# A change to a kernel

A Trainium2 kernel in raw Bass. Each change is traced through the code before it is run; then its result is given, and at the end why.

## The inputs

From the reference program:

~~~python
D_MODEL = 1024
BATCH = 1
SEQ = 1024
DEPTH = 1
GRID_W = 64
CTX_LEN = 256
N_MIXERS = 4
D_MIX = D_MODEL
D_GROUP = D_MIX // N_MIXERS
CHUNK = 64
SHORT_CONV = 3
N_DIR = 2
EPS = 1e-6
N_MOD = 6
GLA_HEADS = 4
GLA_DK = D_GROUP // (2 * GLA_HEADS)
GLA_DV = D_GROUP // GLA_HEADS
GLA_RANK = 16
GLA_TAU = 16.0
HY_ORDER = 2
HY_EMB = 33
HY_BANDS = (HY_EMB - 1) // 2
HY_FILTER_HIDDEN = 64
HY_DECAY_TARGET = 1e-2
HY_FAST_DECAY = 0.3
HY_SLOW_DECAY = 1.5
MB_HEADS = 4
MB_HEADDIM = D_GROUP // MB_HEADS
MB_STATE = 128
MB_GROUPS = 2
MB_CONV_CH = D_GROUP + 2 * MB_GROUPS * MB_STATE
DN_HEADS = 4
DN_DK = D_GROUP // DN_HEADS
DN_DV = D_GROUP // DN_HEADS
N_EXPERTS = 16
EC_CAPACITY = 2
D_EXPERT = 1024
GLA_COLS = 2 * GLA_HEADS * GLA_DK + 2 * D_GROUP + N_DIR * GLA_RANK
HY_COLS = (HY_ORDER + 1) * D_GROUP
MB_COLS = D_GROUP + MB_CONV_CH + N_DIR * MB_HEADS
DN_COLS = 4 * D_GROUP + 2 * N_DIR * DN_HEADS
D_IN_PROJ = GLA_COLS + HY_COLS + MB_COLS + DN_COLS
F32 = jnp.float32
~~~

The reference program's inputs, by name, type and shape:

~~~text
x: float32 [1, 1024, 1024]
c: float32 [1, 1024]
ctx: float32 [1, 256, 1024]
c_ctx: float32 [1024]
w_mod: float32 [1, 1024, 6144]
b_mod: float32 [1, 6144]
norm_g: float32 [1, 4, 1024]
w_in: float32 [1, 1024, 3640]
w_out: float32 [1, 1024, 1024]
gla_w2: float32 [1, 2, 16, 128]
gla_b: float32 [1, 2, 128]
gla_norm: float32 [1, 256]
hy_conv_w: float32 [1, 3, 768]
hy_conv_b: float32 [1, 768]
hy_w1: float32 [1, 33, 64]
hy_b1: float32 [1, 64]
hy_w2: float32 [1, 64, 64]
hy_b2: float32 [1, 64]
hy_w3: float32 [1, 64, 64]
hy_b3: float32 [1, 64]
hy_w4: float32 [1, 64, 1024]
hy_freq: float32 [1, 3, 64]
hy_d: float32 [1, 2, 256]
mb_conv_w: float32 [1, 3, 768]
mb_conv_b: float32 [1, 768]
mb_a_log: float32 [1, 2, 4]
mb_dt_bias: float32 [1, 2, 4]
mb_d: float32 [1, 4]
mb_norm: float32 [1, 256]
dn_conv_w: float32 [1, 3, 768]
dn_a_log: float32 [1, 2, 4]
dn_dt_bias: float32 [1, 2, 4]
dn_norm: float32 [1, 256]
moe_router: float32 [1, 1024, 16]
moe_w_gate: float32 [1, 16, 1024, 1024]
moe_w_up: float32 [1, 16, 1024, 1024]
moe_w_down: float32 [1, 16, 1024, 1024]
~~~

## The kernel

This version passes the check below. Parts that the changes do not touch are left out, as marked.

~~~python
import math
from collections import namedtuple
from contextlib import contextmanager
import numpy as np
import concourse.bass as bass
from concourse import mybir
F32 = mybir.dt.float32
F32R = mybir.dt.float32r
U32 = mybir.dt.uint32
ACT = mybir.ActivationFunctionType
ALU = mybir.AluOpType
AX = mybir.AxisListType
P = 128
D = 1024
# ... lines 15 to 32 left out
NE = 16
# ... lines 34 to 74 left out
        offs, at = {}, 0
# ... lines 76 to 81 left out
HT = HALF // P
# ... lines 83 to 108 left out
    def __init__(self, nc, at, end=SBUF_END):
        self.nc, self.at, self.end = nc, at, end
# ... lines 111 to 126 left out
def Stage(nc, name, sems):
    if len(SPENT) > SPENT_MAX:
        nc.clear_and_free_semaphores(list(SPENT))
        nc.all_engine_barrier()
        SPENT.clear()
    named = {}
    for n in sems.split():
        n, _, ring = n.partition("*")
        got = [nc.alloc_semaphore(f"{name}_{n}{i}") for i in range(int(ring or 1))]
        SPENT.extend(got)
        named[n] = got if ring else got[0]
    with nc.Block() as block:
        yield namedtuple("Signals", ["block", *named])(block, *named.values())
# ... lines 140 to 142 left out
def modulate(nc, S, A):
    with Stage(nc, "mod", f"cond silu_c tabs params rows_in padded x_in*{XB} w_in*8 ss rt xs_done tr evac_a evac_v prod "
                          "row_a row_v cols_done pcols_t m1 chain") as s:
# ... lines 146 to 243 left out
        def _(dve):
            ch = Chain(dve, s.chain)
# ... lines 246 to 292 left out
        def _(pe):
# ... lines 294 to 304 left out
            for i in range(8):
                pe.wait_ge(s.w_in[i], 16)
                j = i // 4
                for n in range(2):
                    for kk in range(PIECE_K):
                        k = PIECE_K * (i % 4) + kk
                        g = 32 * (k % 4)
                        last = nc.tensor.matmul(S.ps[g:g + 32, 2 + 2 * j + n, :], pad[:, k, :],
                                                wm[i][:, kk, n * 512:(n + 1) * 512], start=(k < 4), stop=(k >= 4),
# ... lines 314 to 332 left out
def project_conv(nc, S, A, name, blocks, plan, ctx=True, side=None):
# ... lines 334 to 336 left out
    lat = [not ctx or bool(b.get("latents")) for b in blocks]
    mine = [[c for c in range(NC) if not (lat[i] and chunks[c][0] < CTX)] for i in range(len(blocks))]
    base = [sum(len(m) for m in mine[:i]) for i in range(len(blocks) + 1)]
    lo = [LAT_AT if x else CTX_AT for x in lat]
    with Stage(nc, name, "zeroed prod evac centre conv_ch conv_done tok_t tok_e cm_done "
# ... lines 342 to 345 left out
        NB = len(blocks)
        toks = [i for i, b in enumerate(blocks) if b["tok"] is not None]
        groups = {i: ((2, 6), (6, 10)) if lat[i] else ((0, 2), (2, 6), (6, 10)) for i in toks}
        turned = {i: sum(len(groups[j]) for j in toks if j < i) for i in toks}
# ... lines 350 to 353 left out
        def dst(i):
            return blocks[i]["cm"] if blocks[i]["cm"] is not None else out[i % 2][:, :]
        @s.block.gpsimd
        def _(pool):
# ... lines 358 to 361 left out
            last.then_inc(s.zeroed, 1)
        def to_tokens(pe, i):
            b = blocks[i]
# ... lines 365 to 379 left out
        def _(pe):
            pe.wait_ge(S.w_ready, S.w_count)
            for i, b in enumerate(blocks):
                for c in mine[i]:
                    t0, n = chunks[c]
                    if i >= 2 and base[i - 2] + sum(x <= c for x in mine[i - 2]):
                        pe.wait_ge(s.evac, base[i - 2] + sum(x <= c for x in mine[i - 2]))
# ... lines 387 to 390 left out
                if i >= 1 and blocks[i - 1]["tok"] is not None:
# ... lines 392 to 394 left out
            if blocks[NB - 1]["tok"] is not None:
                to_tokens(pe, NB - 1)
        @s.block.scalar
        def _(act):
            act.wait_ge(s.zeroed, 1)
            def finish(i):
                b = blocks[i]
                act.wait_ge(s.conv_done, i + 1)
                if i >= 2 and blocks[i - 2]["tok"] is not None and blocks[i - 2]["cm"] is None:
# ... lines 404 to 410 left out
            for i, b in enumerate(blocks):
# ... lines 412 to 442 left out
        def _(dve):
            ch = Chain(dve, s.conv_ch)
            def copy_tokens(i):
                b = blocks[i]
                for g, (t0, t1) in enumerate(groups[i]):
# ... lines 448 to 451 left out
                    nc.vector.tensor_copy(b["tok"][:, t0 - a0:t1 - a0, :], src[:, :, b.get("sub", 0):P]
                                          ).then_inc(s.tok_e, 1)
            for i, b in enumerate(blocks):
                if i >= 1 and blocks[i - 1]["tok"] is not None:
# ... lines 456 to 466 left out
            if blocks[NB - 1]["tok"] is not None:
# ... lines 468 to 483 left out
def head_norm(nc, S, name, o, gate, norm_w, gate_first, block0, plan, colmajor, extra=None, loads=None):
    with Stage(nc, name, "sil weighed sq red rt chain tr cp") as s:
# ... lines 486 to 488 left out
        st = plan.take(name + "_stat", [P, 3, n])
# ... lines 490 to 495 left out
        def _(act):
# ... lines 497 to 500 left out
            for i in range(4):
                act.wait_ge(s.tr, i + 1)
                kb, half = i // 2, i % 2
                if colmajor:
                    d = S.yT[:, block0 + kb, :].rearrange("p (r w) -> p w r", w=GRID_W)
                    d = d[:, half * 32:half * 32 + 32, :]
                    src = S.ps[:, i % 2, :].rearrange("p (w r) -> p w r", r=GRID_H)
                else:
                    d = S.yT[:, block0 + kb, half * 512:half * 512 + 512]
# ... lines 510 to 512 left out
        def _(dve):
            ch = Chain(dve, s.chain)
# ... lines 515 to 536 left out
        def _(pe):
            pe.wait_ge(s.sq, 1)
            for i in range(4):
                kb, half = i // 2, i % 2
                if i >= 2:
                    pe.wait_ge(s.cp, i - 1)
                for t in range(4):
                    last = nc.tensor.transpose(S.ps[:, i % 2, t * P:(t + 1) * P],
                                               o[:, half * 4 + t, kb * P:(kb + 1) * P], S.t("ident"))
# ... lines 546 to 550 left out
def gla(nc, S, A):
    plan = Plan(nc, S.stage_at)
    v = plan.take("gla_v", [P, T, DG])
    og = plan.take("gla_og", [P, LT, DG])
# ... lines 555 to 564 left out
    with Stage(nc, "gla_p", "tabs ones w2 w2_in prod evac tp tp_out z e1 e2 abs_done chain wm_in*4 mod_in g_one added "
# ... lines 566 to 577 left out
        for t in range(T):
            jobs.append((t, 256, 512 if t >= CT else 256))
            dsts.append([(v[:, t, :], 0, DG)] + ([(og[:, t - CT, :], DG, DG)] if t >= CT else []))
        @s.block.sync
        def _(sp):
# ... lines 583 to 600 left out
            sp.dma_start(A["rows"], mrow[:, 0, :]).then_inc(s.rows_st, 16)
# ... lines 602 to 652 left out
        def _(act):
# ... lines 654 to 676 left out
            rows = S.ps[:, 6:8, 0:320].rearrange("p b (t c) -> p b t c", c=64)
            nc.scalar.activation(S.dn_raw[:, :, :].rearrange("p (b t) c -> p b t c", b=2), rows[:, :, :, 32:48], ACT.Copy)
            dtf = S.dt[:, :, :, :].rearrange("p (b t) d h -> p b t (d h)", b=2)
            nc.scalar.activation(dtf, rows[:, :, :, 0:8], ACT.Copy).then_inc(s.g_out, 1)
# ... lines 681 to 689 left out
        def _(dve):
            ch = Chain(dve, s.chain)
# ... lines 692 to 715 left out
    plan.at = mark
    with Stage(nc, "gla_s", "cum exps prep_v prep_p attn masked o kv s_use s_ch o_out chain") as s:
# ... lines 718 to 727 left out
        U = units()
        N = len(U)
# ... lines 730 to 733 left out
        def _(pe):
            for n in range(N + 2):
                if n < N:
# ... lines 737 to 743 left out
                if 1 <= n <= N:
# ... lines 745 to 773 left out
        def _(act):
            for n in range(N):
# ... lines 776 to 787 left out
        def _(pool):
            for n in range(N):
# ... lines 790 to 800 left out
        def _(dve):
            ch = Chain(dve, s.chain)
# ... lines 803 to 838 left out
            for n in range(N + 3):
                if NX <= n - 3:
                    take(n - 3)
                if NX <= n < N:
                    prep(n)
                if 1 <= n <= N:
# ... lines 845 to 847 left out
    plan.at = mark
    head_norm(nc, S, "gla_n", o, og, S.gla_norm, False, 0, plan, False)
# ... lines 850 to 907 left out
def mamba(nc, S, A):
# ... lines 909 to 922 left out
    blocks = []
    for b in range(6):
        cm = None if b < 2 else (bT if b < 4 else cT)[:, b % 2, :]
        tok = (xt if b < 2 else bt)[:, :, (b % 2) * P:(b % 2 + 1) * P] if b < 4 else None
        blocks.append(dict(col=256 + b * P, tap=24 + b, step=6, bias=42 + b, silu=True, colmajor=True, cm=cm, tok=tok,
                           latents=b >= 4))
    for b in range(2):
        blocks.append(dict(col=b * P, tap=66, step=1, bias=None, silu=False, colmajor=True, cm=None,
                           tok=z[:, :, b * P:(b + 1) * P], latents=True))
    project_conv(nc, S, A, "mb_c", blocks, Plan(nc, small), side=gates)
    plan.at = mark
    with Stage(nc, "mb_s", "rows rel seg cb at xdt xde y y_out st s_new chain") as s:
# ... lines 935 to 940 left out
        U = units()
        N = len(U)
# ... lines 943 to 946 left out
        def _(pe):
            for n in range(N + 2):
                if NX <= n < N:
# ... lines 950 to 957 left out
                    last.then_inc(s.rows, 1)
# ... lines 959 to 962 left out
                if 1 <= n <= N:
# ... lines 964 to 988 left out
        def _(act):
            for n in range(NX, N):
                act.wait_ge(s.rel, n + 1 - NX)
                nc.scalar.activation(sg[n % 2][:, :, :], sg[n % 2][:, :, :], ACT.Exp).then_inc(s.seg, 1)
        @s.block.gpsimd
        def _(pool):
            for n in range(N):
                _, st, d, t = U[n]
                if n >= NX + 3:
                    pool.wait_ge(s.y, n - 2 - NX)
                if n >= 3:
                    pool.wait_ge(s.st, n - 2)
                nc.gpsimd.tensor_tensor(xd[n % 3][:, :].rearrange("p (h v) -> p h v", v=HV),
                                        xt[:, t, :].rearrange("p (h v) -> p h v", v=HV),
                                        dt[:, t, d, :].unsqueeze(2).to_broadcast([P, HEADS, HV]), ALU.mult
                                        ).then_inc(s.xdt, 1)
                pool.wait_ge(s.xdt, n + 1)
                nc.gpsimd.tensor_tensor(xe[n % 3][:, :].rearrange("p (h v) -> p h v", v=HV),
                                        xd[n % 3][:, :].rearrange("p (h v) -> p h v", v=HV),
                                        eu[:, 1, d, t * HEADS:(t + 1) * HEADS].unsqueeze(2).to_broadcast([P, HEADS, HV]),
                                        ALU.mult).then_inc(s.xde, 1)
        @s.block.vector
        def _(dve):
            ch = Chain(dve, s.chain)
            for d in range(2):
                ch(nc.vector.memset(St[d][:, :], 0.0))
            def front(n):
                _, st, d, t = U[n]
                dve.wait_ge(s.rows, n + 1 - NX)
                if n >= NX + 2:
                    dve.wait_ge(s.at, n - 1 - NX)
                for h in range(HEADS):
                    c = t * HEADS + h
                    last = nc.vector.scalar_tensor_tensor(sg[n % 2][:, h, :], S.ps[:, n % 2, h * P:(h + 1) * P],
                                                          cu[:, 0, d, c:c + 1], S.t("neg_" + "fb"[d]),
                                                          ALU.subtract, ALU.add)
                last.then_inc(s.rel, 1)
            def scores(n):
                dve.wait_ge(s.seg, n + 1 - NX)
                dve.wait_ge(s.cb, n + 1 - NX)
                if n >= NX + 2:
                    dve.wait_ge(s.y, n - 1 - NX)
                nc.vector.tensor_tensor(am[n % 2][:, :, :].rearrange("p (g r) c -> p g r c", g=2),
                                        sg[n % 2][:, :, :].rearrange("p (g r) c -> p g r c", g=2),
                                        S.ps[:, 2 + n % 2, 0:DG].rearrange("p (g c) -> p g c", g=2).unsqueeze(2)
                                        .to_broadcast([P, 2, 2, P]), ALU.mult).then_inc(s.at, 1)
            def tail(m):
                _, st, d, t = U[m]
                cols = slice(t * HEADS, (t + 1) * HEADS)
                if m >= NX:
                    dve.wait_ge(s.y, m + 1 - NX)
                    ch(nc.vector.tensor_tensor(yo[m % 2][:, :].rearrange("p (h v) -> p h v", v=HV),
                                               S.ps[:, 4 + m % 2, DG:2 * DG].rearrange("p (h v) -> p h v", v=HV),
                                               eu[:, 0, d, cols].unsqueeze(2).to_broadcast([P, HEADS, HV]), ALU.mult))
                    if not st < T - st + 1:
                        dve.wait_ge(s.y_out, 2 * (T + 1 - st) + (1 - d) + 1 - NX)
                        ch(nc.vector.tensor_tensor(yo[m % 2][:, :], yo[m % 2][:, :], o[:, t - CT, :], ALU.add))
                    nc.vector.tensor_tensor(o[:, t - CT, :], yo[m % 2][:, :], S.ps[:, 4 + m % 2, 0:DG], ALU.add
                                            ).then_inc(s.y_out, 1)
                sd = St[d][:, :].rearrange("p (h v) -> p h v", v=HV)
                ch(nc.vector.tensor_tensor(sd, sd, eu[:, 2, d, cols].unsqueeze(2).to_broadcast([P, HEADS, HV]), ALU.mult))
                dve.wait_ge(s.st, m + 1)
                nc.vector.tensor_tensor(St[d][:, :], St[d][:, :], S.ps[:, 6 + m % 2, 0:DG], ALU.add
                                        ).then_inc(s.s_new, 1)
            for n in range(N + 3):
                if n >= 3:
                    tail(n - 3)
                if NX <= n - 1 < N:
                    scores(n - 1)
                if NX <= n < N:
                    front(n)
    plan.at = mark
    def skip(dve, ch):
        xl = xt[:, CT:T, :]
        for h in range(HEADS):
            hs = slice(h * HV, (h + 1) * HV)
            ch(nc.vector.scalar_tensor_tensor(o[:, :, hs], xl[:, :, hs], S.mb_d[:, h:h + 1], o[:, :, hs],
# ... lines 1066 to 1072 stand in the diff
    return x[:, t, d, :].unsqueeze(2).to_broadcast([P, HEADS, HV])
def deltanet(nc, S, A):
    plan = Plan(nc, S.stage_at)
    vt = plan.take("dn_v", [P, T, DG])
    kt = plan.take("dn_k", [P, T, DG])
    o = plan.take("dn_o", [P, LT, DG])
    work_at = plan.at
    kT = plan.take("dn_kT", [P, 2, TOK])
    qT = plan.take("dn_qT", [P, 2, SEQ])
    og = plan.take("dn_og", [P, LT, DG])
    ga = plan.take("dn_g", [P, T, 2, HEADS])
    be = plan.take("dn_beta", [P, T, 2, HEADS])
    bec = plan.take("dn_beta_cum", [P, T, 2, HEADS])
    cu = plan.take("dn_cum", [P, 3, 2, T * HEADS])
    eu = plan.take("dn_cum_exp", [P, 3, 2, T * HEADS])
    dec = plan.take("dn_state_decay", [P, 2, T, 2])
    mark = plan.at
    qt = nc.alloc_sbuf_tensor_at("dn_q", [P, LT, DG], F32, offset=work_at - LT * DG * 4)
    blocks = []
    for b in range(6):
        tok = (qt, kt, vt)[b // 2][:, :, (b % 2) * P:(b % 2 + 1) * P]
        blocks.append(dict(col=b * P, tap=48 + b, step=6, bias=None, silu=True, colmajor=False, cm=None, tok=tok,
                           latents=b < 2))
    project_conv(nc, S, A, "dn_c", blocks, Plan(nc, work_at))
    gates_and_norms(nc, S, A, qt, kt, qT, kT, S.dn_raw, ga, be, bec, cu, eu, dec, og, Plan(nc, mark))
    low = Plan(nc, S.yT_at + 2 * SEQ * 4)
    bl = low.take("dn_block_l", [P, DB, DB])
    bd = low.take("dn_block_inv", [P, DB, DB])
    low = Plan(nc, S.yT_at + 6 * SEQ * 4, S.hT_at)
    bu = low.take("dn_block_u", [P, DB, DB])
    btmp = low.take("dn_block_tmp", [P, DB * DB])
    ring = Plan(nc, S.stage_at - KD * WCOLS * 4, S.stage_at)
    MT, AT, B1, B2 = [[ring.take(f"dn_{n}{i}", [P, HEADS, P]) for i in range(4)] for n in ("mT", "attnT", "diag", "diagT")]
    mt_in = [nc.alloc_semaphore(f"dn_mt_in{i}") for i in range(4)]
    bd_in = [nc.alloc_semaphore(f"dn_bd_in{i}") for i in range(4)]
    at_in = [nc.alloc_semaphore(f"dn_at_in{i}") for i in range(4)]
    ma_st = [nc.alloc_semaphore(f"dn_ma_st{i}") for i in range(DN_RING)]
    g_in = nc.alloc_semaphore("dn_gather")
# ... lines 1111 to 1121 stand in the diff
            q = blocks_at(st, d) + 4 * h
            ap = bass.AP(tensor=A["dn_ma"].tensor, offset=n * P * 1024 + h * P,
# ... lines 1124 to 1148 stand in the diff
            sp.dma_start(B1[i][c, :, c], ap).then_inc(bd_in[i], 16)
    def load_mt(sp, st):
        for d in range(2):
            i = 2 * d + st % 2
            sp.dma_start(flat(MT[i]), A["dn_ma"][2 * st + d, :, 0:512]).then_inc(mt_in[i], 16)
    def load_attn(sp, st):
        for d in range(2):
            i = 2 * d + st % 2
            sp.dma_start(flat(AT[i]), A["dn_ma"][2 * st + d, :, 512:1024]).then_inc(at_in[i], 16)
    def clear(ops, ch):
        ch(ops.memset(bd[:, :, :], 0.0))
        return ops.memset(bd[:, :, :].rearrange("q r c -> q (r c)")[:, 0:DB * DB:DB + 1], 1.0)
    def take_blocks(ops):
        ops.tensor_copy(bl[64:P, :, :], bu[64:P, :, :])
        return ops.tensor_copy(bl[0:64, :, :], bu[0:64, :, :].rearrange("q r c -> q c r"))
    def substitute(ops, ch):
        for j in range(DB - 1):
            i, c = DB - 1 - j, j + 1
            t = btmp[:, 0:i * c].rearrange("q (i c) -> q i c", c=c)
            ch(ops.tensor_tensor(t, bl[:, j + 1:DB, j:j + 1].to_broadcast([P, i, c]),
                                 bd[:, j:j + 1, 0:c].to_broadcast([P, i, c]), ALU.mult))
            last = ops.tensor_tensor(bd[:, j + 1:DB, 0:c], bd[:, j + 1:DB, 0:c], t, ALU.subtract)
            if j < DB - 2:
                ch(last)
        return last
    plan = Plan(nc, mark)
    with Stage(nc, "dn_a", "r_in*5 e0 e kb kb_v kbt kbc kbc_a em em_v kk qk mt at og og_out zeroed cleared taken sub d_st chain pchain") as s:
        R = [plan.take(f"dn_rel{i}", [P, HEADS, P]) for i in range(5)]
        Kb = [plan.take(f"dn_k_beta{i}", [P, DG]) for i in range(2)]
        KbT = [plan.take(f"dn_k_betaT{i}", [P, 2, P]) for i in range(2)]
        MA = [plan.take(f"dn_ma{i}", [P, 2, HEADS, P]) for i in range(DN_RING)]
        def load(eng, n):
            _, st, d, t = U[n]
            rows = A["dn_cum"][(d * T + t) * HEADS:(d * T + t + 1) * HEADS, :].rearrange("h c -> (h c)")
            eng.dma_start(flat(R[n % 5]), rows.partition_broadcast(P)).then_inc(s.r_in[n % 5], 16)
        @s.block.sync
        def _(sp):
            def store(n):
                b = n % DN_RING
                sp.wait_ge(s.mt, n + 1)
                if n < NX:
                    sp.dma_start(A["dn_ma"][n, :, 0:512], MA[b][:, 0, :, :].rearrange("p h c -> p (h c)")
                                 ).then_inc(ma_st[b], 16)
                    return
                sp.wait_ge(s.at, lat(n))
                sp.dma_start(A["dn_ma"][n], MA[b][:, :, :, :].rearrange("p a h c -> p (a h c)")).then_inc(ma_st[b], 16)
            def blocks(n):
                sp.wait_ge(s.mt, n + 1)
# ... lines 1197 to 1213 stand in the diff
            for st in range(2):
                load_mt(sp, st)
            sp.wait_ge(s.taken, 1)
            collect(sp, 1)
# ... lines 1218 to 1226 stand in the diff
                if n < HEAD + 2:
                    pe.wait_ge(s.kb, n + 1)
                else:
                    pe.wait_ge(s.kb_v, n - HEAD - 1)
                if n >= 1:
                    if n - 1 < HEAD:
                        pe.wait_ge(s.kbc, n)
                    else:
                        pe.wait_ge(s.kbc_a, n - HEAD)
                for p in range(2):
                    last = nc.tensor.transpose(S.ps[:, 6, p * P:(p + 1) * P], Kb[n % 2][:, p * P:(p + 1) * P], S.t("ident"))
                last.then_inc(s.kbt, 1)
            def gate(t):
                if t > OG_AHEAD:
                    pe.wait_ge(s.og_out, t - OG_AHEAD)
                for k in range(KD):
                    last = nc.tensor.matmul(S.ps[:, 7, 0:DG], S.hT[:, k, (CT + t) * P:(CT + t + 1) * P],
                                            S.w[:, k, 768:768 + DG], start=(k == 0), stop=(k == KD - 1))
                last.then_inc(s.og, 1)
            gate(OG_AHEAD)
            turn(0)
            for n in range(N):
                _, st, d, t = U[n]
                ts_ = slice(t * P, (t + 1) * P)
                if n < HEAD:
                    pe.wait_ge(s.kbc, n + 1)
                else:
                    pe.wait_ge(s.kbc_a, n + 1 - HEAD)
                if n >= 2:
                    pe.wait_ge(s.mt, n - 1)
                for h in range(HEADS):
                    r = slice((h % 2) * HV, (h % 2 + 1) * HV)
                    last = nc.tensor.matmul(S.ps[:, 2 * (n % 2) + h % 2, h // 2 * P:(h // 2 + 1) * P], kT[r, h // 2, ts_],
                                            KbT[n % 2][r, h // 2, :], start=True, stop=True)
                last.then_inc(s.kk, 1)
                if n + 1 < N:
                    turn(n + 1)
                if HEAD <= n < HEAD + LT - OG_AHEAD - 1:
                    gate(n - HEAD + OG_AHEAD + 1)
                if n >= NX:
                    m = n - NX
                    if m >= 1:
                        pe.wait_ge(s.at, m)
                    tl = slice((t - CT) * P, (t - CT + 1) * P)
                    for h in range(HEADS):
                        r = slice((h % 2) * HV, (h % 2 + 1) * HV)
                        last = nc.tensor.matmul(S.ps[:, 4 + h % 2, h // 2 * P:(h // 2 + 1) * P], kT[r, h // 2, ts_],
                                                qT[r, h // 2, tl], start=True, stop=True)
                    last.then_inc(s.qk, 1)
        @s.block.scalar
        def _(act):
            for n in range(N):
                _, st, d, t = U[n]
                act.wait_ge(s.r_in[n % 5], 16 * (n // 5 + 1))
                for h in range(HEADS):
                    c = t * HEADS + h
                    last = nc.scalar.activation(R[n % 5][:, h, :], R[n % 5][:, h, :], ACT.Relu,
                                                bias=cu[:, 0, d, c:c + 1], scale=-1.0)
                last.then_inc(s.e0, 1)
                act.wait_ge(s.e0, n + 1)
                nc.scalar.activation(flat(R[n % 5]), flat(R[n % 5]), ACT.Exp, scale=-1.0).then_inc(s.e, 1)
                if n >= HEAD:
                    act.wait_ge(s.kbt, n + 1)
                    nc.scalar.activation(KbT[n % 2][:, :, :].rearrange("p a c -> p (a c)"), S.ps[:, 6, 0:DG], ACT.Copy
                                         ).then_inc(s.kbc_a, 1)
                for g in range(OG_AHEAD, LT):
                    if n == (0 if g == OG_AHEAD else HEAD + g - OG_AHEAD):
                        act.wait_ge(s.og, g - OG_AHEAD + 1)
                        nc.scalar.activation(og[:, g, :], S.ps[:, 7, 0:DG], ACT.Copy).then_inc(s.og_out, 1)
                if 2 <= n < N - 3:
                    act.wait_ge(s.mt, n - 1)
                    if n - 2 >= HEAD:
                        act.wait_ge(s.em_v, n - 2 - HEAD + 1)
                    elif n - 2 >= NX:
                        act.wait_ge(s.em, lat(n - 2))
                    load(nc.scalar, n + 3)
        @s.block.gpsimd
        def _(pool):
            pc = Chain(pool, s.pchain)
            def scaled(n):
                _, st, d, t = U[n]
                if n >= 2:
                    pool.wait_ge(s.kbt, n - 1)
                heads = lambda x: x.rearrange("p (h v) -> p h v", v=HV)
                nc.gpsimd.tensor_tensor(heads(Kb[n % 2][:, :]), heads(kt[:, t, :]), row_cols(be, t, d), ALU.mult
                                        ).then_inc(s.kb, 1)
            scaled(0)
            scaled(1)
            clear(nc.gpsimd, pc).then_inc(s.cleared, 1)
            for n in range(HEAD):
                _, st, d, t = U[n]
                scaled(n + 2)
                if n >= NX:
                    pool.wait_ge(s.e, n + 1)
                    if n >= DN_RING:
                        pool.wait_ge(ma_st[n % DN_RING], stored(n % DN_RING, n))
                    tri = S.t("tri_" + "fb"[d]).unsqueeze(1).to_broadcast([P, HEADS, P])
                    nc.gpsimd.tensor_tensor(MA[n % DN_RING][:, 1, :, :], R[n % 5][:, :, :], tri, ALU.mult).then_inc(s.em, 1)
            pool.wait_ge(s.em, HEAD - NX)
            pool.wait_ge(g_in, gathered(0))
            take_blocks(nc.gpsimd).then_inc(s.taken, 1)
            pool.wait_ge(s.taken, 1)
            pool.wait_ge(s.cleared, 1)
            substitute(nc.gpsimd, pc).then_inc(s.sub, 1)
        @s.block.vector
        def _(dve):
            by_row = lambda x: x.rearrange("p (a r) c -> p r a c", r=2)
            pairs = lambda b: S.ps[:, b:b + 2, 0:2 * P].rearrange("p r (a c) -> p r a c", c=P)
            def turned(n):
                dve.wait_ge(s.kbt, n + 1)
                nc.vector.tensor_copy(KbT[n % 2][:, :, :].rearrange("p a c -> p (a c)"), S.ps[:, 6, 0:DG]).then_inc(s.kbc, 1)
            def scaled(n):
                _, st, d, t = U[n]
                dve.wait_ge(s.kbt, n - 1)
                heads = lambda x: x.rearrange("p (h v) -> p h v", v=HV)
                nc.vector.tensor_tensor(heads(Kb[n % 2][:, :]), heads(kt[:, t, :]), row_cols(be, t, d), ALU.mult
                                        ).then_inc(s.kb_v, 1)
            def products(n):
                dve.wait_ge(s.e, n + 1)
                dve.wait_ge(s.kk, n + 1)
                if n >= DN_RING:
                    dve.wait_ge(ma_st[n % DN_RING], stored(n % DN_RING, n))
                nc.vector.tensor_tensor(by_row(MA[n % DN_RING][:, 0, :, :]), by_row(R[n % 5][:, :, :]), pairs(2 * (n % 2)), ALU.mult
                                        ).then_inc(s.mt, 1)
                if n >= NX:
                    m = n - NX
                    if n < HEAD:
                        dve.wait_ge(s.em, m + 1)
                    else:
                        tri = S.t("tri_" + "fb"[U[n][2]]).unsqueeze(1).to_broadcast([P, HEADS, P])
                        nc.vector.tensor_tensor(MA[n % DN_RING][:, 1, :, :], R[n % 5][:, :, :], tri, ALU.mult
                                                ).then_inc(s.em_v, 1)
                        dve.wait_ge(s.em_v, n - HEAD + 1)
                    dve.wait_ge(s.qk, m + 1)
                    nc.vector.tensor_tensor(by_row(MA[n % DN_RING][:, 1, :, :]), by_row(MA[n % DN_RING][:, 1, :, :]), pairs(4), ALU.mult
                                            ).then_inc(s.at, 1)
            turned(0)
            for n in range(HEAD):
                if n + 1 < HEAD:
                    turned(n + 1)
                products(n)
            for n in range(HEAD, N):
                if n + 2 < N:
                    scaled(n + 2)
                products(n)
                if n == HEAD + LT - OG_AHEAD:
                    dve.wait_ge(s.og_out, LT - OG_AHEAD)
                    for x in B1:
                        last = nc.vector.memset(x[:, :, :], 0.0)
                    last.then_inc(s.zeroed, 1)
    plan = Plan(nc, mark)
    with Stage(nc, "dn_s", "p5 p_sb pd tb dt rhs y yc z zc dz x tr wt ws vn qo ke kv s_new av o_out zero taken sub d_st chain "
                           "pchain") as s:
        Pm = [plan.take(f"dn_p{d}", [P, HEADS, P]) for d in range(2)]
        DT = [plan.take(f"dn_invT{d}", [P, HEADS, P]) for d in range(2)]
        rhs = [plan.take(f"dn_rhs{d}", [P, HEADS, 2, HV]) for d in range(2)]
        St = [plan.take(f"dn_state{d}", [P, DG]) for d in range(2)]
        Y = [plan.take(f"dn_uw{d}", [P, 2, HEADS, HV]) for d in range(2)]
        Z = plan.take("dn_z", [P, HEADS, P])
        wT = [plan.take(f"dn_wT{d}", [P, 2, P]) for d in range(2)]
        vn = [plan.take(f"dn_vnew{d}", [P, DG]) for d in range(2)]
        ke = [plan.take(f"dn_kend{d}", [P, DG]) for d in range(2)]
        oq = [plan.take(f"dn_oq{d}", [P, DG]) for d in range(2)]
        top, bot = slice(0, HV), slice(HV, P)
        early, late = (top, bot), (bot, top)
        def unit(st, d):
            return 2 * st + d, ORDER["fb"[d]][st], 4 * d, 2 * d + st % 2
        @s.block.sync
# ... lines 1395 to 1407 stand in the diff
                sp.wait_ge(s.z, 2 * st - 2)
                for d in range(2):
                    load_blocks(sp, st, d)
                load_mt(sp, st)
                if st >= 4:
                    sp.wait_ge(s.av, 2 * st - 2 - NX)
                load_attn(sp, st)
        @s.block.gpsimd
        def _(pool):
            pc = Chain(pool, s.pchain)
            for g in (1, 2):
                if g > 1:
                    pool.wait_ge(s.d_st, 16 * (g - 1))
                pc(clear(nc.gpsimd, pc))
                pool.wait_ge(g_in, gathered(g))
                take_blocks(nc.gpsimd).then_inc(s.taken, 1)
                pool.wait_ge(s.taken, g)
                substitute(nc.gpsimd, pc).then_inc(s.sub, 1)
        @s.block.tensor
        def _(pe):
            def p5(st, d):
                n, t, b, i = unit(st, d)
                pe.wait_ge(mt_in[i], 16 * (st // 2 + 1))
                if d == 0:
                    pe.wait_ge(bd_in[i], 64 * (st // 2 + 1))
                else:
                    pe.wait_ge(s.tb, n + 1)
                if st:
                    pe.wait_ge(s.zc, n - 1)
                D = (B1, B2)[d][i]
                for h in range(HEADS):
                    last = nc.tensor.matmul(S.ps[:, b, h * P:(h + 1) * P], MT[i][:, h, :], D[:, h, :],
                                            start=True, stop=True)
                last.then_inc(s.p5, 1)
            def pd(st, d):
                n, t, b, i = unit(st, d)
                pe.wait_ge(s.p_sb, n + 1)
                pe.wait_ge(s.tb, n + 1)
                if st:
                    pe.wait_ge(s.wt, n - 1)
                D = (B2, B1)[d][i]
                for h in range(HEADS):
                    last = nc.tensor.matmul(S.ps[:, b + 1, h * P:(h + 1) * P], Pm[d][:, h, :], D[:, h, :],
                                            start=True, stop=True)
                last.then_inc(s.pd, 1)
            def y(st, d):
                n, t, b, i = unit(st, d)
                pe.wait_ge(s.dt, n + 1)
                pe.wait_ge(s.rhs, n + 1)
                for h in range(HEADS):
                    last = nc.tensor.matmul(S.ps[:, b + 1, h * P:(h + 1) * P], DT[d][:, h, :],
                                            rhs[d][:, h, :, :].rearrange("p a c -> p (a c)"), start=True, stop=True)
                last.then_inc(s.y, 1)
            def z(st):
                for h in range(HEADS):
                    for d in range(2):
                        n, t, b, i = unit(st, d)
                        e, l = early[d], late[d]
                        if h == 0:
                            pe.wait_ge(s.yc, n + 1)
                        ins = nc.tensor.matmul(S.ps[l, b, h * P:(h + 1) * P].rearrange("p (a c) -> p a c", a=2),
                                               MT[i][e, h, l], Y[d][e, :, h, :], start=True, stop=True)
                        if h == HEADS - 1:
                            ins.then_inc(s.z, 1)
            def dz(st):
                for h in range(HEADS):
                    for d in range(2):
                        n, t, b, i = unit(st, d)
                        l = late[d]
                        if h == 0:
                            pe.wait_ge(s.zc, n + 1)
                        ins = nc.tensor.matmul(S.ps[l, b + 1, h * P:(h + 1) * P], DT[d][l, h, l], Z[l, h, :],
                                               start=True, stop=True)
                        if h == HEADS - 1:
                            ins.then_inc(s.dz, 1)
            def tr(st, d):
                n, t, b, i = unit(st, d)
# ... lines 1485 to 1507 left out
            def kv(st, d):
# ... lines 1509 to 1513 left out
                for h in range(HEADS):
                    r, c = slice((h % 2) * HV, (h % 2 + 1) * HV), slice(h * HV, (h + 1) * HV)
# ... lines 1516 to 1518 left out
            def av(st, d):
# ... lines 1520 to 1524 left out
                for h in range(HEADS):
                    c = slice(h * HV, (h + 1) * HV)
# ... lines 1527 to 1559 left out
        def _(act):
            def k_end(st, d):
# ... lines 1562 to 1564 left out
                for h in range(HEADS):
                    c, q = slice(h * HV, (h + 1) * HV), t * HEADS + h
                    last = nc.scalar.activation(ke[d][:, c], kt[:, t, c], ACT.Copy, scale=eu[:, 1, d, q:q + 1])
                last.then_inc(s.ke, 1)
            def right(st, d):
# ... lines 1570 to 1572 left out
                for h in range(HEADS):
                    c = slice(h * HV, (h + 1) * HV)
# ... lines 1575 to 1579 left out
            for b in range(DN_RING):
                act.wait_ge(ma_st[b], stored(b, N))
# ... lines 1582 to 1607 left out
        def _(dve):
            ch = Chain(dve, s.chain)
# ... lines 1610 to 1623 left out
            def state(st, d):
                n, t, b, i = unit(st, d)
                dve.wait_ge(s.kv, n + 1)
                for p in range(2):
                    c = slice(p * P, (p + 1) * P)
# ... lines 1629 to 1631 left out
            def queries(st, d):
# ... lines 1633 to 1635 left out
                cols = slice(t * HEADS, (t + 1) * HEADS)
# ... lines 1637 to 1693 left out
    SPENT.extend(mt_in + bd_in + at_in + ma_st + [g_in])
    head_norm(nc, S, "dn_n", o, og, S.dn_norm, False, 6, Plan(nc, work_at), False,
              loads=lambda sp: load_weights(sp, S, A, HY0, HY_COLS))
def gates_and_norms(nc, S, A, qt, kt, qT, kT, raw, ga, be, bec, cu, eu, dec, og, plan):
    with Stage(nc, "dn_l", "sqq sqk redq redk rt qn kn tr tr_a tr_v biased sg ab e1 e2 ea sp sums cums exps rows_t rows_o "
                           "rows_st og og_out chain") as s:
# ... lines 1700 to 1704 left out
        rows = plan.take("dn_rows", [T * 8, P])
# ... lines 1706 to 1712 left out
        def _(sp):
            sp.wait_ge(s.rows_o, 1)
            sp.dma_start(A["dn_cum"], rows[:, :]).then_inc(s.rows_st, 16)
            sp.wait_ge(s.rows_st, 16)
        @s.block.tensor
        def _(pe):
            pe.wait_ge(S.w_ready, S.w_count)
            for t in range(OG_AHEAD):
# ... lines 1721 to 1723 left out
                last.then_inc(s.og, 1)
# ... lines 1725 to 1746 left out
        def _(act):
# ... lines 1748 to 1764 left out
            for t in range(OG_AHEAD):
                act.wait_ge(s.og, t + 1)
                nc.scalar.activation(og[:, t, :], S.ps[:, 5 + 2 * t, 0:DG], ACT.Copy).then_inc(s.og_out, 1)
# ... lines 1768 to 1775 left out
            nc.scalar.activation(rows[:, :], S.ps[0:T * 8, 4, 0:P], ACT.Copy).then_inc(s.rows_o, 1)
        @s.block.vector
        def _(dve):
            ch = Chain(dve, s.chain)
# ... lines 1780 to 1822 left out
        self.nc, self.A, self.at = nc, A, plan.at
# ... lines 1824 to 1832 left out
        A, bs, fr, ws = self.A, self.bs, self.fr, self.ws
# ... lines 1834 to 1875 left out
def hyena(nc, S, A):
# ... lines 1877 to 1880 left out
    blocks = []
    for b in range(6):
        cm = S.yT[:, 2 + b % 2, :] if b >= 4 else None
        tok = (v if b < 2 else x1)[:, :, (b % 2) * P:(b % 2 + 1) * P] if b < 4 else None
        blocks.append(dict(col=b * P, tap=b, step=6, bias=18 + b, silu=False, colmajor=False, cm=cm, tok=tok,
# ... lines 1886 to 1888 left out
    project_conv(nc, S, A, "hy_c", blocks, plan, ctx=False, side=side)
# ... lines 1890 to 1896 left out
    with Stage(nc, "hy_f", "win_in tables taps tapped zeroed sd") as s:
# ... lines 1898 to 1922 left out
        def _(dve):
            dve.wait_ge(s.win_in, 16)
            for i in range(2 * LT):
# ... lines 1926 to 1932 left out
                if lt == 0:
                    dve.wait_ge(s.tapped, i + 1)
                    nc.vector.memset(tap[i % 2][0:1, 1, :], 0.0).then_inc(s.zeroed, 1)
        @s.block.gpsimd
        def _(pool):
            for i in range(2 * LT):
                lt, q = i // 2, i % 2
                pool.wait_ge(s.tapped, i + 1)
                if lt == 0:
                    pool.wait_ge(s.zeroed, i + 1)
# ... lines 1943 to 1947 left out
    kb = plan.take("hy_k_b", [P, 2, HT, 2, DG])
    with Stage(nc, "hy_k", "tab*2 sums even prod d_in chain") as s:
# ... lines 1950 to 1982 left out
        def _(dve):
            ch = Chain(dve, s.chain)
            dve.wait_ge(s.d_in, 16)
            for b in range(HT):
# ... lines 1987 to 1994 left out
                nc.vector.tensor_tensor(flat(kb, 0), S.ps[:, bank + 3, :], ev[b % 2][:, 1, :], ALU.add)
                nc.vector.tensor_tensor(flat(kb, 1), S.ps[:, bank + 3, :], ev[b % 2][:, 1, :], ALU.subtract
# ... lines 1997 to 2001 left out
    with Stage(nc, "hy_d", "tab w_out fwd even x pq uw y inv z fin") as s:
# ... lines 2003 to 2066 left out
        def _(dve):
            for o in range(2):
                for b in range(HT):
# ... lines 2070 to 2078 left out
                    for p, k in ((p1, kr), (p2, kb)):
# ... lines 2080 to 2111 left out
def project_out(nc, S, A):
    wo = S.w_out
    low = Plan(nc, S.hT_at, S.hT_at + KD * D * 4)
    rows = low.take("row_broadcasts", [P, 3, D])
# ... lines 2116 to 2122 left out
    st = low.take("out_stats", [P, LT, 8])
    x1, affT = S.x1, S.affT
    with Stage(nc, "out", "rows_in r_in x_in*2 y ss rt y_sc x1d ss2 rt2 h2m h2d h2s*2 tr ht_a ht_v lg mx ex af at at_o "
                          "chain zero zst") as s:
        @s.block.sync
        def _(sp):
            sp.dma_start(rt[:, :, :], A["moe_router"][0].rearrange("(k p) n -> p k n", p=P)).then_inc(s.r_in, 16)
            for j in range(3):
                sp.dma_start(rows[:, j, :], A["rows"][j, :].partition_broadcast(P)).then_inc(s.rows_in, 16)
# ... lines 2132 to 2149 left out
        def _(pool):
            for t in range(LT):
# ... lines 2152 to 2156 left out
                nc.gpsimd.tensor_tensor(h2[t % 2][:, :], h2[t % 2][:, :], rows[:, 2, :], ALU.add).then_inc(s.h2d, 1)
# ... lines 2158 to 2181 left out
        def _(pe):
            pe.wait_ge(s.r_in, 16)
# ... lines 2184 to 2226 left out
        def _(dve):
            ch = Chain(dve, s.chain)
# ... lines 2229 to 2232 left out
            for t in range(LT + 3):
# ... lines 2234 to 2245 left out
                if t < LT:
# ... lines 2247 to 2251 left out
                    nc.vector.scalar_tensor_tensor(tm[t % 2][:, :], y, st[:, t, 2:3], rows[:, 0, :], ALU.mult, ALU.mult
# ... lines 2253 to 2258 left out
                    nc.vector.scalar_tensor_tensor(h2[t % 2][:, :], x1[:, t, :], st[:, t, 2:3], rows[:, 1, :],
# ... lines 2260 to 2265 left out
PIECES, RAW, RING, EARLY = 12, 6, 4, 4
# ... lines 2267 to 2278 left out
def experts(nc, S, A):
    N = NE * PIECES
# ... lines 2281 to 2294 left out
    lists, second = 2 * HALF_AT, slice(HALF_AT, HALF_AT + NE)
# ... lines 2296 to 2304 left out
    with Stage(nc, "moe", "chain picked turned cols hi lo used xtr xh_done xl_done sg hid atr ah al y") as s:
        @s.block.sync
        def _(sp):
            for q in range(EARLY, N):
# ... lines 2309 to 2341 left out
        def product(pe, q, h, l, bank):
            k0, w = 2 * piece_at(q)[2], q % RING
            pe.wait_ge(s.lo, q + 1)
            for k in range(2):
                for j in range(2):
                    out, c, kk = S.ps[:, bank + j, :], k * D + j * 512, k0 + k
                    nc.tensor.matmul(out, h[:, kk, :], wh[w][:, c:c + 512], start=kk == 0, stop=False)
                    nc.tensor.matmul(out, h[:, kk, :], wl[w][:, c:c + 512], start=False, stop=False)
                    last = nc.tensor.matmul(out, l[:, kk, :], wh[w][:, c:c + 512], start=False, stop=kk == KD - 1)
            last.then_inc(s.used, 1)
        @s.block.tensor
        def _(pe):
            pe.wait_ge(s.picked, 1)
            first = slice(0, NE)
# ... lines 2356 to 2409 left out
        def _(act):
# ... lines 2411 to 2436 left out
            weigh(act, NE - 1, N)
# ... lines 2438 to 2455 left out
        def _(dve):
            ch = Chain(dve, s.chain)
            R = CAP // 8
            for r in range(R):
                src = S.affT if r == 0 else work
                c = slice(8 * r, 8 * r + 8)
# ... lines 2462 to 2496 left out
def finish(nc, S, A):
# ... lines 2498 to 2501 left out
    st = plan.take("moe_stats", [P, LT, 3])
    with Stage(nc, "fin", f"g_in m_in*{LT} ss rt chain sc out st") as s:
        @s.block.sync
        def _(sp):
            sp.dma_start(g[:, :], A["rows"][3, :].partition_broadcast(P)).then_inc(s.g_in, 16)
# ... lines 2507 to 2523 left out
        def _(dve):
            ch = Chain(dve, s.chain)
            dve.wait_ge(s.g_in, 16)
# ... lines 2527 to 2534 left out
def program(nc, A, stages=STAGES):
# ... lines 2536 to 2579 left out
    with nc.psum_tensor("ps", [P, 8, BANK], F32) as ps, nc.semaphore("w_ready") as w_ready, \
# ... lines 2581 to 2586 left out
        with Stage(nc, "init", "done") as s:
# ... lines 2588 to 2596 left out
        with Stage(nc, "end", "") as s:
# ... lines 2598 to 2607 left out
def declare(nc, arrays):
    A = {n: nc.dram_tensor("in_" + n, a.shape, F32, kind="ExternalInput").ap() for n, a in arrays.items()}
    A["rows"] = nc.dram_tensor("rows", (4, D), F32, kind="Internal").ap()
    for n, shape in (("dn_cum", (T * 8, P)), ("dn_ma", (2 * T, P, 1024)), ("dn_d", (3, P, 1024)), ("dn_u", (2, P, 1024))):
        A[n] = nc.dram_tensor(n, shape, F32, kind="Internal").ap()
# ... lines 2613 to 2626 left out
~~~

## The check

Each version is built for the chip and then run in the instruction-level simulator with its race detector on. The run must end, and the outputs must be finite and agree with the reference within bounds. A version can fail by a data race, a semaphore race, a deadlock, NaN or inf, wrong values, a read of memory that it has not written, or a refusal by the build. The simulator fills memory that was never written with NaN and refuses most reads of bytes that still belong to an earlier tile. The race detector takes semaphore waits and drains, with what follows from them, as order. Queue order serves between TensorE's matmuls and transposes, except in the row-tile case below; on another engine it does not order a compute instruction's write after an earlier compute instruction's read, whatever the distance. It also counts as data races, when nothing orders them, two engines on one PSUM bank and 32-partition quadrant, reads included; two matmuls from different row tiles of one tiling mode into one bank and quadrant; and two Pool instructions in which different Q7 cores both read or both write the same 16 partitions, the cores being counted from each operand's start partition. A wait on an engine's compute instruction covers its earlier compute instructions. Most reads of SBUF or PSUM bytes last written under another tensor's name are refused, padding included.

## Change 1, to the kernel above

~~~diff
--- before.py
+++ after.py
@@ -1066,7 +1066,7 @@
                                               ALU.mult, ALU.add))
     head_norm(nc, S, "mb_n", o, z, S.mb_norm, True, 4, plan, True, skip)
 DB = 32
-DN_GROUP = 8
+DN_STEPS = (0, 3, 7, 10)
 DN_RING = 4
 OG_AHEAD = 2
 def row_cols(x, t, d):
@@ -1111,11 +1111,14 @@
     flat = lambda x: x[:, :, :].rearrange("p h c -> p (h c)")
     U = units()
     N = len(U)
-    HEAD = DN_GROUP + 3
+    FIRST, SECOND = 2 * DN_STEPS[1], 2 * DN_STEPS[2]
+    HEAD = FIRST + 3
     def lat(n):
         return n + 1 - NX
+    def group(st):
+        return sum(st >= x for x in DN_STEPS[1:])
     def blocks_at(st, d):
-        return d * 64 + st % 4 * 16
+        return d * 64 + (st - DN_STEPS[group(st)]) * 16
     def gather(sp, n):
         _, st, d, _ = U[n]
         for h in range(HEADS):
@@ -1124,25 +1127,25 @@
                          ap=[[DB * 1024 + DB, 4], [1024, DB], [1, DB]])
             sp.dma_start(bu[q:q + 4, :, :], ap).then_inc(g_in, 16)
     def gathered(g):
-        return 16 * (g + 1) if g < 2 else 32 + 64 * (N - 2 * DN_GROUP)
+        return 16 * (g + 1) if g < 2 else 32 + 64 * (N - SECOND)
     def stored(b, n):
-        return sum(80 if m < 2 * DN_GROUP else 16 for m in range(b, n, DN_RING))
+        return sum(80 if m < SECOND else 16 for m in range(b, n, DN_RING))
     def store_blocks(sp, n, tile, sem):
         _, st, d, _ = U[n]
-        at = st // 4 * P * 1024 + blocks_at(st, d) * 1024
+        at = group(st) * P * 1024 + blocks_at(st, d) * 1024
         for b in range(4):
             c = slice(DB * b, DB * b + DB)
             ap = bass.AP(tensor=A["dn_u"].tensor, offset=at + b * 1024, ap=[[DB, DB], [4096, HEADS], [1, DB]])
             sp.dma_start(ap, tile[c, 0, :, c]).then_inc(sem, 16)
     def collect(sp, g):
         for b in range(DN_RING):
-            sp.wait_ge(ma_st[b], stored(b, (g + 1) * DN_GROUP))
+            sp.wait_ge(ma_st[b], stored(b, 2 * DN_STEPS[g + 1]))
         sp.dma_start(bu[:, :, :].rearrange("q r c -> q (r c)"), A["dn_u"][g]).then_inc(g_in, 16)
     def put_blocks(sp, g, sem):
         sp.dma_start(A["dn_d"][g], bd[:, :, :].rearrange("q r c -> q (r c)")).then_inc(sem, 16)
     def load_blocks(sp, st, d):
         i = 2 * d + st % 2
-        at = st // 4 * P * 1024 + blocks_at(st, d) * 1024
+        at = group(st) * P * 1024 + blocks_at(st, d) * 1024
         for b in range(4):
             c = slice(DB * b, DB * b + DB)
             ap = bass.AP(tensor=A["dn_d"].tensor, offset=at + b * 1024, ap=[[DB, DB], [4096, HEADS], [1, DB]])
@@ -1197,17 +1200,15 @@
                 store_blocks(sp, n, MA[n % DN_RING], ma_st[n % DN_RING])
             for n in range(5):
                 load(sp, n)
-            for n in range(DN_GROUP):
+            for n in range(FIRST):
                 blocks(n)
                 store(n)
-            store(DN_GROUP)
             collect(sp, 0)
-            blocks(DN_GROUP)
-            for n in range(DN_GROUP + 1, HEAD):
+            for n in range(FIRST, HEAD):
                 blocks(n)
                 store(n)
             for n in range(HEAD, N):
-                if n < 2 * DN_GROUP:
+                if n < SECOND:
                     blocks(n)
                 store(n)
             sp.wait_ge(s.zeroed, 1)
@@ -1218,9 +1219,8 @@
             sp.wait_ge(s.sub, 1)
             put_blocks(sp, 0, s.d_st)
             sp.wait_ge(s.d_st, 16)
-            for st in range(2):
-                for d in range(2):
-                    load_blocks(sp, st, d)
+            for d in range(2):
+                load_blocks(sp, 0, d)
         @s.block.tensor
         def _(pe):
             def turn(n):
@@ -1395,13 +1395,15 @@
         def _(sp):
             for b in range(DN_RING):
                 sp.wait_ge(ma_st[b], stored(b, N))
+            for d in range(2):
+                load_blocks(sp, 1, d)
             for st in range(2, T):
                 if st == 3:
                     sp.wait_ge(s.taken, 1)
-                    for n in range(2 * DN_GROUP, N):
+                    for n in range(SECOND, N):
                         gather(sp, n)
-                if st in (4, 8):
-                    g = st // 4
+                if st in DN_STEPS:
+                    g = group(st)
                     sp.wait_ge(s.sub, g)
                     put_blocks(sp, g, s.d_st)
                     sp.wait_ge(s.d_st, 16 * g)
~~~

### Trace

Step 1. Hunks in order.
- `DN_GROUP = 8` becomes `DN_STEPS = (0, 3, 7, 10)`.
- `FIRST`, `SECOND` and `HEAD` are derived from it, and `group(st)` and `blocks_at` set the row positions in `bu`, `bd`, `dn_u` and `dn_d`.
- `gathered` and `stored` change the thresholds for `g_in` and `ma_st`. `store_blocks`, `collect` and `load_blocks` use the new group index.
- The dn_a sync queue: `collect(sp, 0)` now follows unit FIRST-1, the split around unit 8 goes, and block stores stop at SECOND.
- The end of dn_a loads diagonal blocks for step 0 only.
- The dn_s sync queue loads step 1 first, gathers units SECOND..N-1, and switches groups at `st in DN_STEPS`.

Step 2. Numbers. SEQ 1024 plus CTX 256 gives 1280 tokens, so T = 10, LT = 8, CT = 2. There are two units per step (`return 2 * st + d`), so N = 20. `m = n - NX` with latents from step 2 gives NX = 4. FIRST = 6, SECOND = 14, HEAD = 9 (it was 11). The groups are steps 0-2, 3-6 and 7-9, that is units 0-5, 6-13 and 14-19.

Step 3. Does the moved HEAD keep the Kb handover matched? Pool runs `scaled(0)`, `scaled(1)`, then `scaled(n + 2)` for n = 0..8, so `kb` reaches 11. PE `turn(n)` waits `s.kb` for n < 11. At n = 11 it waits `kb_v` >= 11-9-1 = 1. DVE's first `scaled(n + 2)` at n = 9 is unit 11. The last one is unit 19, the ninth, and turn(19) waits 9. `kbc` counts 9 turns by DVE, units 0..8. ACT takes units 9..19 and PE waits `kbc_a` >= n+1-9. These counts agree.

Step 4. The gates. PE issues gate(3) at n = 9 and gate(7) at n = 13. ACT evacuates g = 2 at n = 0 and g = 3..7 at n = 10..14. gate(4) at n = 10 waits `og_out` >= 2, which ACT supplies at n = 10 after kbt 11. That kbt was given by turn(10), issued by PE at n = 9. DVE reaches n == HEAD+LT-OG_AHEAD = 15 and waits `og_out` >= 6, all available by ACT's trip 14. Only then does it memset B1, which lies in the weight space. No cycle appears, and N = 20 still contains trip 15.

Step 5. `em`: Pool produces units 4..8, five increments, and `pool.wait_ge(s.em, HEAD - NX)` asks for 5. DVE's `em_v` starts at unit 9. ACT's reload of `R` after unit n-2 chooses `em_v` from 9 upward, `em` with `lat(n-2)` below. Consistent.

Step 6. `ma_st`. A unit below 14 makes four block stores and one full store, 80 counts. Later units make 16. The sync loops call `blocks(n)` for n = 0..5, 6..8 and 9..13, each with a `store(n)`, so `stored` matches. `collect(0)` waits ring 0: units 0, 4 = 160; ring 2: unit 2 = 80. Nothing later has been issued then, so the values are exact. Can `collect(1)` be met by a mixture? Ring 2 waits stored(2, 14) = 240, and unit 14 adds to the same semaphore. `products(14)` itself waits `ma_st[2]` >= stored(2, 14) = 240 before `mt`, and the store waits `mt`, so unit 14's increment follows 240. In ring 0, unit 16 is held by stored(0, 16) = 320 the same way. Full counts are reached before the next increment, as the Trainium skill's DMA page on 16-count completion requires.

Step 7. `g_in`: two collects give 32, and six gathered units with four heads give 64 each, so 416 = 32 + 64*6. Correct. The gathers for units 14-19 go to rows 0..47 and 64..111 of `bu`, after `taken` 1. The other rows of `bu` keep group 1's bytes.

Step 8. Do the block stores fill what `collect` reads? `store_blocks` writes rows `blocks_at + 4*h + b`, sixteen per unit: offset `at + b * 1024`, step 4096 over heads. Group 0 has local steps 0, 1, 2:
- d = 0: rows 0-15, 16-31, 32-47.
- d = 1: rows 64-79, 80-95, 96-111.

Rows 48-63 and 112-127 of `A["dn_u"][0]` get no store. Formerly step 3 filled exactly those. Group 1 has four steps (3..6) and fills all 128 rows of `A["dn_u"][1]`, but that is a different slab.

Step 9. The read: `sp.dma_start(bu[:, :, :].rearrange("q r c -> q (r c)"), A["dn_u"][g])` with g = 0 takes all 128 rows. `dn_u` is declared `kind="Internal"`, with shape (2, P, 1024), and no input fills it. The only printed writer is `store_blocks`, and omitted lines show none that can be relied on. So 32 rows of 1024 values are read before any write, on every schedule, and the simulator fills them with NaN.

Step 10. Does it stay harmless? `take_blocks` copies `bu[64:P]` and `bu[0:64]`, including rows 48-63 and 112-127, and `substitute` works on all P partitions. If those rows arrived as NaN, its products on those partitions would be NaN. Each lane is separate, so rows 0-47 and 64-111 of `bd` remain right. `put_blocks` would then send the NaN rows to `dn_d[0]`, but `load_blocks` for steps 0-2 names only valid rows. The final output would be finite. The check nevertheless counts the unwritten read, and NaN on the way, as failure.

Step 11. The dn_s side. Step 1's blocks go to `B1[1]` and `B1[3]` after `zeroed` and after `d_st` 16 in the earlier stage. `p5(1, 0)` waits `bd_in[1]` >= 64, met by four loads. At st = 3 the queue waits `taken` 1, gathers, waits `sub` 1, puts group 1, then waits `d_st` 16. Pool's second pass waits that 16 before clearing `bd`. At st = 7, `sub` 2 and `d_st` 32 follow. `st in DN_STEPS` cannot match 0 or 10 in range(2, 10). No deadlock is seen.

Step 12. Weighing. Handover counts, ring waits and the group switch agree. The certain fault is the full-slab `collect(sp, 0)` over a group of three steps: a quarter of the slab has no writer. It is met at that DMA, or at Pool's copy of its data, before any output. The forecast is a read of never-written memory, with NaN on the way as its visible form.

Verdict before the run: it reads memory that it has not written, or goes out of bounds (chance of passing: 7 in 100).

### Result

The version produced NaN or inf.

~~~text
NonfiniteError: dn_u has 32768 nan elements, 25%
~~~

## Trying a fix

Steps 8 and 9 found this fault. The message's 32768 elements are 32 rows of 1024, rows 48-63 and 112-127 of `A["dn_u"][0]`, and its 25% is their share of the 128-row slab that `collect(sp, 0)` reads.

~~~diff
--- before.py
+++ after.py
@@ -1128,5 +1128,5 @@
             sp.dma_start(bu[q:q + 4, :, :], ap).then_inc(g_in, 16)
     def gathered(g):
-        return 16 * (g + 1) if g < 2 else 32 + 64 * (N - SECOND)
+        return (64, 96, 96 + 64 * (N - SECOND))[g]
     def stored(b, n):
         return sum(80 if m < SECOND else 16 for m in range(b, n, DN_RING))
@@ -1141,5 +1141,10 @@
         for b in range(DN_RING):
             sp.wait_ge(ma_st[b], stored(b, 2 * DN_STEPS[g + 1]))
-        sp.dma_start(bu[:, :, :].rearrange("q r c -> q (r c)"), A["dn_u"][g]).then_inc(g_in, 16)
+        k = 16 * (DN_STEPS[g + 1] - DN_STEPS[g])
+        for a in (0, 64):
+            for at, w in ((a, k), (a + k, 64 - k)):
+                if w:
+                    sp.dma_start(bu[at:at + w, :, :].rearrange("q r c -> q (r c)"), A["dn_u"][g, a:a + w, :]
+                                 ).then_inc(g_in, 16)
     def put_blocks(sp, g, sem):
         sp.dma_start(A["dn_d"][g], bd[:, :, :].rearrange("q r c -> q (r c)")).then_inc(sem, 16)
~~~

Group 0 now reads only stored rows 0-47 and 64-111. Rows 48-63 and 112-127 of `bu` receive finite copies of rows 0-15 and 64-79, so Pool's full-width work reads nothing unwritten. Four DMAs give `g_in` 64, group 1's two bring 96, and the 24 gathers bring 480, matching `gathered`. The spare inverses are never loaded. The main risk is a second fault in the moved schedule or in left-out lines, hidden by the early stop. Chance of passing: 77 in 100.

The patched version passed the check.

The patch cures the fault: `collect(sp, 0)` names only stored rows, and the new `g_in` totals let the run finish; it was not run on a chip. That the copies in the skipped rows are needed was not tested alone. They keep full-width work on defined bytes at the price of two further DMAs for group 0; the narrowed read itself takes two DMAs per group, one for each half of the slab. Zeroing `bu` on Pool before the collect would also serve, but needs a wait across engines.

## Why change 1 failed

The deciding rule is the check's: memory never written holds NaN, and most reads of it, this DMA's among them, fail the version even where no output depends on it. `dn_u` is an Internal tensor, so only the kernel's own stores define it. Before the change each collected group had four steps of sixteen rows per direction, which filled both halves of the slab.

On a chip the stray rows would be computed in their own partitions and written to `dn_d` rows that no `load_blocks` of steps 0 to 2 reads. `clear` and the full second collect then replace them. By the code only the checker objects.

The trace in hindsight. The forecast before the run named the right fault and the right DMA.

Step 6 has one false phrase, "four block stores and one full store": units 0 to 3 store only `MA[b][:, 0, :, :]` into `0:512`. The increment is 16 either way, so the 80 stands.

Step 2's T = 10 and NX = 4 are inferred, since their defining lines are left out. Step 9's lack of another writer likewise rests partly on left-out lines; the message settles that those values were unwritten. Step 10's finite output was not run in the failing version. The patched version keeps the step grouping and the moved schedule, and passes, so the handovers that steps 3 to 7 and 11 follow raised no objection. Step 7's total of 416 belongs to one DMA per collect and becomes 480 in the patched version.

To carry over. When equal groups that share a fixed-size DRAM slab become unequal, count the rows that each group's stores fill against the rows that the collecting DMA and the later compute read. If the read is narrowed, check what fills the skipped SBUF rows and whether the semaphore totals follow.
